# A change to a kernel

A Trainium2 kernel in Tile for eight cores. Each change is traced through the code before it is run; then its result is given, and at the end why.

## The inputs

From the reference program:

~~~python
D_MODEL = 2048
BATCH = 1
SEQ = 256
DEPTH = 2
HEAD_DIM = 128
N_Q_HEADS = 8
N_KV_HEADS = 2
GQA_GROUP = N_Q_HEADS // N_KV_HEADS
N_MEM_HEADS = 4
MEM_TOKENS = 256
SGU_GROUPS = 4
SGU_CHUNK = 128
Q_BLOCK = 128
GRID_W = 64
ROPE_THETA = 10000.0
N_BRANCH = 3
EPS = 1e-6
D_FF = -(-8 * D_MODEL // (3 * 256)) * 256
SGU_WIDTH = SGU_GROUPS * HEAD_DIM
Q_WIDTH = N_Q_HEADS * HEAD_DIM
KV_WIDTH = N_KV_HEADS * HEAD_DIM
MEM_WIDTH = N_MEM_HEADS * HEAD_DIM
GATE_WIDTH = N_BRANCH * D_MODEL
IN_WIDTH = 2 * SGU_WIDTH + Q_WIDTH + 2 * KV_WIDTH + MEM_WIDTH + GATE_WIDTH
SPLIT_IDX = [2 * SGU_WIDTH,
             2 * SGU_WIDTH + Q_WIDTH,
             2 * SGU_WIDTH + Q_WIDTH + KV_WIDTH,
             2 * SGU_WIDTH + Q_WIDTH + 2 * KV_WIDTH,
             2 * SGU_WIDTH + Q_WIDTH + 2 * KV_WIDTH + MEM_WIDTH]
kernel_name = "hybrid_gated_sgu_gqa_memxattn_encoder"
_drawn_inputs = setup_float32
def setup_float32(seed: int = 0) -> dict:
    key = jax.random.key(0)
    ks = jax.random.split(key, 24)
    f32 = jnp.float32
    def nrm(k, shape, fan_in):
        return jax.random.normal(k, shape, f32) * (fan_in ** -0.5)
    def gain(k, shape):
        return 1.0 + 0.05 * jax.random.normal(k, shape, f32)
    L = DEPTH
    return {
        "x": jax.random.normal(ks[0], (BATCH, SEQ, D_MODEL), f32),
        "mem": jax.random.normal(ks[1], (BATCH, MEM_TOKENS, D_MODEL), f32),
        "norm_mix": gain(ks[2], (L, D_MODEL)),
        "w_in": nrm(ks[3], (L, D_MODEL, IN_WIDTH), D_MODEL),
        "gate_b": 0.01 * jax.random.normal(ks[4], (L, N_BRANCH, D_MODEL), f32),
        "sgu_norm": gain(ks[5], (L, HEAD_DIM)),
        "sgu_w": nrm(ks[6], (L, SGU_GROUPS, SGU_CHUNK, SGU_CHUNK), SGU_CHUNK),
        "sgu_b": 1.0 + 0.05 * jax.random.normal(ks[7], (L, SGU_GROUPS, SGU_CHUNK), f32),
        "q_norm": gain(ks[8], (L, HEAD_DIM)),
        "k_norm": gain(ks[9], (L, HEAD_DIM)),
        "mem_norm": gain(ks[10], (L, D_MODEL)),
        "w_mem_kv": nrm(ks[11], (L, D_MODEL, 2 * MEM_WIDTH), D_MODEL),
        "mq_norm": gain(ks[12], (L, HEAD_DIM)),
        "mk_norm": gain(ks[13], (L, HEAD_DIM)),
        "w_br_sgu": nrm(ks[14], (L, SGU_WIDTH, D_MODEL), SGU_WIDTH),
        "w_br_attn": nrm(ks[15], (L, Q_WIDTH, D_MODEL), Q_WIDTH),
        "w_br_mem": nrm(ks[16], (L, MEM_WIDTH, D_MODEL), MEM_WIDTH),
        "w_out": nrm(ks[17], (L, D_MODEL, D_MODEL), D_MODEL),
        "norm_ffn": gain(ks[18], (L, D_MODEL)),
        "w_gate_up": nrm(ks[19], (L, D_MODEL, 2 * D_FF), D_MODEL),
        "w_down": nrm(ks[20], (L, D_FF, D_MODEL), D_FF),
    }
def setup_float32(seed=0):
    import zlib
    import numpy as np
    out = dict(_drawn_inputs(seed))
    spreads = {}
    factors = {'gate_b': 8.0,
     'q_norm': 8.0,
     'k_norm': 8.0,
     'mem_norm': 8.0,
     'mq_norm': 8.0,
     'mk_norm': 8.0}
    for name, (base, spread) in spreads.items():
        noise = np.random.default_rng([zlib.crc32(name.encode()), seed]).standard_normal(out[name].shape)
        drawn = base * np.exp(spread * noise) if base else spread * noise
        out[name] = __import__('jax').numpy.asarray(drawn.astype(out[name].dtype))
    for name, factor in factors.items():
        out[name] = (out[name] * factor).astype(out[name].dtype)
    return out
def setup_inputs():
    return {k: jnp.asarray(v).astype(jnp.bfloat16) for k, v in setup_float32(0).items()}
~~~

## The kernel

This version passes the check below.

~~~python
import numpy as np
import concourse.bass as bass
from concourse import mybir
BF = mybir.dt.bfloat16
F16 = mybir.dt.float16
F32 = mybir.dt.float32
ACT = mybir.ActivationFunctionType
ALU = mybir.AluOpType
AX = mybir.AxisListType
ET = mybir.EngineType
ALL = [list(range(8))]
EPS = 1e-6
D = 2048
FS = 704
def input_shard_spec():
    a = ("core_a", "core_b", "hbm")
    return {
        "gate_b": (None, None, a),
        "norm_ffn": (None, a),
        "w_out": (None, None, a),
        "w_down": (None, a, None),
        "w_br_sgu": (None, None, a),
        "w_br_attn": (None, None, a),
        "w_br_mem": (None, None, a),
    }
def rope_consts():
    half = 64
    inv = 10000.0 ** (-np.arange(0, half, 2, dtype=np.float32) / half)
    t = np.arange(256)
    ar = (t // 64).astype(np.float32)[:, None] * inv[None, :]
    ac = (t % 64).astype(np.float32)[:, None] * inv[None, :]
    c = np.concatenate([np.cos(ar), np.cos(ar), np.cos(ac), np.cos(ac)], 1)
    s = np.concatenate([-np.sin(ar), np.sin(ar), -np.sin(ac), np.sin(ac)], 1)
    o = np.stack([c, s], 0).reshape(2, 2, 128, 128).transpose(2, 0, 1, 3)
    return np.ascontiguousarray(o.astype(np.float32))
def kernel(tc, ins, outs):
    from contextlib import ExitStack
    with ExitStack() as es:
        _body(es, tc, ins, outs)
def _body(es, tc, ins, outs):
    nc = tc.nc
    out = outs[0]
    V, S, P, T, SP = nc.vector, nc.scalar, nc.gpsimd, nc.tensor, nc.sync
    pool = es.enter_context(tc.sbuf_pool(name="sb", bufs=1))
    wp = es.enter_context(tc.sbuf_pool(name="w", bufs=1))
    tp = es.enter_context(tc.sbuf_pool(name="tmp", bufs=2))
    pp = es.enter_context(tc.psum_pool(name="ps", bufs=8))
    def ps(shape, dt=F32):
        return pp.tile(shape, dt, name="ps", tag="ps")
    def sb(shape, dt, name, bufs=None, tag=None):
        kw = {"name": name}
        if tag:
            kw["tag"] = tag
        if bufs:
            kw["bufs"] = bufs
        return tp.tile(shape, dt, **kw)
    xg = pool.tile([128, 2, 8, 256], F16, name="xg")
    x1g = pool.tile([128, 2, 8, 256], F16, name="x1g")
    yg = pool.tile([128, 2, 8, 256], F16, name="yg")
    bg = pool.tile([128, 2, 8, 256], F16, name="bg")
    rb = [pool.tile([128, 8, 256], BF, name=f"rb{b}") for b in range(2)]
    g1 = pool.tile([128, 8, 268], F16, name="g1")
    vss = pool.tile([128, 2, 3], F32, name="vss")
    sg1 = pool.tile([128, 8, 2], F32, name="sg1")
    sg2 = pool.tile([128, 8, 2], F32, name="sg2")
    res = pool.tile([128, 2, 256], F32, name="res")
    ygb = yg[:].bitcast(BF)
    ident = pool.tile([128, 128], BF, name="ident")
    identh = pool.tile([128, 128], F16, name="identh")
    identf = pool.tile([128, 128], F32, name="identf")
    onesf = pool.tile([128, 128], F32, name="onesf")
    onesb = pool.tile([128, 2], BF, name="onesb")
    vecs = pool.tile([52, 128], BF, name="vecs")
    vec0 = pool.tile([16, 128], BF, name="vec0")
    vt = pool.tile([128, 68], F32, name="vt")
    rope = sb([128, 2, 2, 128], F32, "rope", bufs=1, tag="ape")
    shared = [xg[:], x1g[:], yg[:], bg[:], rb[0][:], rb[1][:], g1[:],
              sg1[:], sg2[:]]
    cc = es.enter_context(tc.collective(replica_groups=ALL, shared_outs=shared, sems=32))
    sem_i = [0]
    tick = pool.tile([1, 1], F32, name="tick")
    def bcast(dst, src, pattern, kind="repeat"):
        s = cc.sems[sem_i[0]]
        sem_i[0] += 1
        inc = cc.remote_dma_broadcast_einops(dst, src, remote_sem=s, **{kind: pattern})
        cc.wait_inc(s, inc, acquire=[dst])
    es.enter_context(tc.manual_schedule(engines={ET.PE, ET.SP, ET.DVE, ET.Activation, ET.Pool}))
    wq = []
    free = [True]
    hold = []
    def sync_dep(a, b, why):
        tc.add_manual_dep(a.ins, b.ins.name,
                          mybir.DependencyInfo(mybir.DependencyClass.Sync, mybir.DependencyReason.DATA), reason=why)
    def wdma(dst, src):
        d = SP.dma_start(out=dst, in_=src)
        if len(wq) >= 3 and not free[0]:
            sync_dep(d, wq[-3], "dma window")
        while hold:
            sync_dep(d, hold.pop(), "exchange first")
        wq.append(d)
        return d
    W = {}
    def load_small(l, parts=(0, 1, 2, 3), bs=(0, 1)):
        wi = ins["w_in"][l].rearrange("(r b p) n -> p b r n", b=2, p=128)
        if ("s", l) not in W:
            W["s", l] = [wp.tile([128, 8, 384], BF, name=f"ws{b}") for b in range(2)]
        sl = ((0, 0, 64), (64, 512, 64), (128, 2048, 128), (256, 1024, 128))
        for b in bs:
            for o, c0, n in [sl[i] for i in parts]:
                wdma(W["s", l][b][:, :, o:o + n], wi[:, b, :, bass.ds(pid * n + c0, n)])
    def load_mem(l):
        wm = ins["w_mem_kv"][l].rearrange("(k p) n -> p k n", p=128)
        t = W["m", l] = wp.tile([128, 16, 256], BF, name="wm")
        wdma(t[:, :, 0:128], wm[:, :, bass.ds((pid // 2) * 128, 128)])
        wdma(t[:, :, 128:192], wm[:, :, bass.ds(pid * 64 + 512, 64)])
    def load_gates(l, pieces=range(6)):
        wi = ins["w_in"][l].rearrange("(r b p) n -> p b r n", b=2, p=128)
        for i in pieces:
            b, br = i // 3, i % 3
            if True:
                t = wp.tile([128, 8, 256], BF, name="wg", tag="wbig", bufs=8)
                wdma(t[:], wi[:, b, :, bass.ds(pid * 256 + 3072 + br * 2048, 256)])
                W["g", l, b, br] = t
    def load_br(l, parts=(0, 1)):
        if 0 in parts:
            t = wp.tile([128, 8, 256], BF, name="wbsm")
            wdma(t[0:64], ins["w_br_sgu"][l].rearrange("(r p) n -> p r n", p=64))
            wdma(t[64:128], ins["w_br_mem"][l].rearrange("(r p) n -> p r n", p=64))
            W["bsm", l] = t
        if 1 in parts:
            t = wp.tile([128, 8, 256], BF, name="wba")
            wdma(t[:], ins["w_br_attn"][l].rearrange("(r p) n -> p r n", p=128))
            W["ba", l] = t
    def load_out(l, bs=(0, 1)):
        wo = ins["w_out"][l].rearrange("(r b p) n -> p b r n", b=2, p=128)
        for b in bs:
            t = wp.tile([128, 8, 256], BF, name=f"wo{b}")
            wdma(t[:], wo[:, b])
            W["o", l, b] = t
    def load_gu(l, pieces):
        wu = ins["w_gate_up"][l].rearrange("(r b p) n -> p b r n", b=2, p=128)
        for i in pieces:
            b, h = i // 4, i % 4
            if True:
                t = wp.tile([128, 2, 2 * FS], BF, name="wu", tag="wbig", bufs=8)
                R2 = slice(2 * h, 2 * h + 2)
                wdma(t[:, :, 0:FS], wu[:, b, R2, bass.ds(pid * FS, FS)])
                wdma(t[:, :, FS + 64:2 * FS], wu[:, b, R2, bass.ds(pid * FS + 5632, FS - 64)])
                SP.dma_start(out=t[:, :, FS:FS + 64], in_=wu[:, b, R2, bass.ds(pid * FS + 5632 + FS - 64, 64)])
                W["u", l, b, h] = t
    def load_down(l):
        wd = ins["w_down"][l]
        for j in range(5):
            t = wp.tile([128, 2048], BF, name=f"wd{j}")
            wdma(t[:], wd[j * 128:j * 128 + 128])
            W["d", l, j] = t
        t = wp.tile([128, 2, 512], BF, name="wd5")
        v = wd[640:704].rearrange("p (q i c) -> i p q c", i=2, c=512)
        for i in range(2):
            wdma(t[64 * i:64 * i + 64], v[i])
        W["d", l, 5] = t
    xs = [wp.tile([128, 8, 256], BF, name=n)[:].rearrange("p r t -> p (r t)") for n in ("wbsm", "wba")]
    ms = [wp.tile([128, 8, 256], BF, name=n)[:].rearrange("p r t -> p (r t)") for n in ("wo0", "wo1")]
    xown = sb([128, 2, 256], BF, "xown", bufs=1, tag="ysb")
    mown = sb([128, 2, 256], BF, "mown", bufs=1, tag="sqd")
    xr = ins["x"].rearrange("b (c p) d -> p (b c) d", p=128)
    mr = ins["mem"].rearrange("b (c p) d -> p (b c) d", p=128)
    wdma(xs[0], xr[:, 0])
    wdma(xs[1], xr[:, 1])
    SP.dma_start(out=vec0[:], in_=ins["norm_mix"][0].rearrange("(k p) -> k p", p=128))
    pid = nc.partition_id()
    S.dma_start(out=vecs[0:32], in_=ins["mem_norm"].rearrange("l (k p) -> (l k) p", p=128))
    S.dma_start(out=vecs[32:34], in_=ins["norm_mix"][1][bass.ds(pid * 256, 256)].rearrange("(k p) -> k p", p=128))
    S.dma_start(out=vecs[34:38], in_=ins["norm_ffn"].rearrange("l (k p) -> (l k) p", p=128))
    S.dma_start(out=vecs[38:50], in_=ins["gate_b"].rearrange("l x (k p) -> (l x k) p", p=128))
    S.dma_start(out=vecs[50:52], in_=ins["sgu_b"][:, bass.ds(pid // 2, 1), :].rearrange("l o p -> (l o) p"))
    rc = nc.inline_tensor(rope_consts(), name="ropeconst")
    gq = sb([128, 4, 2, 128], BF, "gq", bufs=1, tag="mpe")
    gsg = pool.tile([128, 2, 64], BF, name="gsg")
    swr = sb([128, 2, 128], BF, "swr", bufs=1, tag="vsel")
    load_small(0, (0, 1, 2))
    free[0] = False
    load_gates(0, [0])
    for i, nm in enumerate(("q_norm", "k_norm", "mq_norm", "mk_norm")):
        SP.dma_start(out=gq[:, i], in_=ins[nm][:, :].partition_broadcast(128))
    SP.dma_start(out=mown[:], in_=ins["mem"][:, :, bass.ds(pid * 256, 256)].rearrange("b (c p) d -> p (b c) d", p=128))
    SP.dma_start(out=rope[:], in_=rc[:, :, :, :])
    load_small(0, (3,))
    SP.dma_start(out=gsg[:],
                 in_=ins["sgu_norm"][:, bass.ds((pid % 2) * 64, 64)].partition_broadcast(128))
    SP.dma_start(out=swr[:], in_=ins["sgu_w"][:, bass.ds(pid // 2, 1), :, :].rearrange("l o p q -> p (l o) q"))
    load_gates(0, [1])
    wdma(ms[0], mr[:, 0])
    wdma(ms[1], mr[:, 1])
    load_mem(0)
    load_gates(0, [2, 3, 4, 5])
    load_br(0)
    mhalf = pool.tile([128, 2], F32, name="mhalf")
    V.memset(mhalf[:], -0.5)
    V.memset(onesf[:], 1.0)
    V.memset(onesb[:], 1.0)
    P.memset(identf[:], 0.0)
    P.affine_select(out=identf[:], in_=identf[:], compare_op=ALU.not_equal, fill=1.0, base=0,
                    pattern=[[-1, 128]], channel_multiplier=1)
    V.tensor_copy(ident[:], identf[:])
    V.tensor_copy(identh[:], identf[:])
    mh6 = pool.tile([128, 6], F32, name="mh6")
    V.memset(mh6[:], -0.5)
    def rstd_from(dst, ss, n, m=1.0):
        w = dst.shape[-1]
        P.tensor_scalar(dst, ss, m / n, EPS * m, ALU.mult, ALU.add)
        P.tensor_tensor(dst, dst, mh6[:, 0:w], ALU.pow)
    pv0 = ps([128, 1024], BF)
    T.transpose(pv0[:, 0:16], vec0[:], ident[0:16, 0:16])
    V.tensor_copy(vt[:, 0:16], pv0[:, 0:16])
    gl = sb([128, 1], F32, "gl", bufs=1)
    def act_table(fn):
        S.activation(gl[:], mhalf[:, 0:1], fn)
    act_table(ACT.Gelu)
    for c in range(2):
        P.tensor_copy(xown[:, c, :], xs[c][:, bass.ds(pid * 256, 256)])
    warm = ps([128, 256])
    for k4 in range(4):
        t = ps([128, 4, 256], BF)
        for j in range(4):
            for c in range(2):
                T.transpose(t[:, j, c * 128:(c + 1) * 128], xs[c][:, (k4 * 4 + j) * 128:(k4 * 4 + j + 1) * 128], ident[:])
        for j in range(4):
            k = k4 * 4 + j
            if j < 3:
                V.tensor_scalar(xg[:, k % 2, k // 2, :], t[:, j, :], vt[:, k:k + 1], None, ALU.mult)
            else:
                S.activation(xg[:, k % 2, k // 2, :], t[:, j, :], ACT.Copy, scale=vt[:, k:k + 1])
    junk = yg[:, 0].rearrange("p r t -> p (r t)")
    ssq = pool.tile([128, 2], F32, name="ssq")
    rs = pool.tile([128, 2], F32, name="rs")
    for c in range(2):
        S.activation(junk, xs[c], ACT.Square, accum_out=ssq[:, c:c + 1])
    rstd_from(rs[:], ssq[:], D)
    for i in range(14):
        T.matmul(warm[:], ident[:], xs[0][:, 0:256], start=True, stop=True)
    tabs = [pool.tile([128, 4, 2, 128], F16, name=f"tab{l}") for l in range(2)]
    gmm = pool.tile([128, 2, 128], F32, name="gmm")
    gsf = pool.tile([128, 2, 64], F32, name="gsf")
    swT = pool.tile([128, 2, 128], BF, name="swT")
    def late_prep():
        pv = ps([128, 1024], BF)
        T.transpose(pv[:, 0:52], vecs[:], ident[0:52, 0:52])
        V.tensor_copy(vt[:, 16:68], pv[:, 0:52])
        t = ps([128, 4, 256], BF)
        for b in range(2):
            for c in range(2):
                T.transpose(t[:, b, c * 128:(c + 1) * 128], xown[:, c, b * 128:(b + 1) * 128], ident[:])
        V.tensor_copy(res[:], t[:, 0:2, :])
        t = ps([128, 1024], BF)
        for l in range(2):
            T.transpose(t[:, l * 128:(l + 1) * 128], swr[:, l, :], ident[:])
        V.tensor_copy(swT[:], t[:, 0:256].rearrange("p (l q) -> p l q", l=2))
        V.tensor_scalar(gsf[:], gsg[:], 128 ** 0.5, None, ALU.mult)
        P.tensor_tensor(gmm[:], gq[:, 2], gq[:, 3], ALU.mult)
    def rope_tabs(E, l):
        tab = tabs[l]
        for i in range(2):
            g = gq[:, i, l, :]
            gb = g.unsqueeze(1).broadcast_to([128, 2, 128])
            E.tensor_tensor(tab[:, 2 * i], rope[:, 0], gb, ALU.mult)
            gv = g.rearrange("p (h s d) -> p h s d", h=2, s=2)
            for c in range(2):
                tv = tab[:, 2 * i + 1, c, :].rearrange("p (h s d) -> p h s d", h=2, s=2)
                rv = rope[:, 1, c, :].rearrange("p (h s d) -> p h s d", h=2, s=2)
                for x in range(2):
                    E.tensor_tensor(tv[:, :, x, :], rv[:, :, x, :], gv[:, :, 1 - x, :], ALU.mult)
    memT = pool.tile([128, 16, 256], BF, name="memT")
    mssq = pool.tile([128, 2], F32, name="mssq")
    rsm = pool.tile([128, 2], F32, name="rsm")
    def mem_prep():
        ts = []
        for k4 in range(4):
            t = ps([128, 4, 256], BF)
            for j in range(4):
                for c in range(2):
                    T.transpose(t[:, j, c * 128:(c + 1) * 128], ms[c][:, (k4 * 4 + j) * 128:(k4 * 4 + j + 1) * 128], ident[:])
            ts.append(t)
        return ts
    memT0 = yg[:].rearrange("p b r t -> p (b r) t")
    def mem_copy0(ts, k4):
        for j in range(4):
            k = k4 * 4 + j
            if j < 2:
                V.tensor_scalar(memT0[:, k, :], ts[k4][:, j, :], vt[:, 16 + k:17 + k], None, ALU.mult)
            else:
                S.activation(memT0[:, k, :], ts[k4][:, j, :], ACT.Copy, scale=vt[:, 16 + k:17 + k])
    def mem_copy(ts, k4):
        if k4 % 2:
            S.activation(memT[:, k4 * 4:k4 * 4 + 4, :], ts[k4][:], ACT.Copy)
        else:
            V.tensor_copy(memT[:, k4 * 4:k4 * 4 + 4, :], ts[k4][:])
    MK = {}
    outw = []
    tick_a1 = []
    MKT = {}
    MKS = {}
    def mem_scale(E, l, hs=(0, 1)):
        wm = W["m", l]
        for h in hs:
            k = slice(h * 8, h * 8 + 8)
            E.tensor_tensor(wm[:, k, 0:192].bitcast(F16), wm[:, k, 0:192],
                            vt[:, 16 + 16 * l + 8 * h:24 + 16 * l + 8 * h].unsqueeze(2).broadcast_to([128, 8, 192]), ALU.mult)
    def mem_kv(l):
        wms = W["m", l][:].bitcast(F16) if l else W["m", l]
        mT = memT if l else memT0
        t = ps([128, 2, 192])
        def mm(k, c):
            T.matmul(t[:, c, :], mT[:, k, c * 128:(c + 1) * 128], wms[:, k, 0:192], start=(k == 0 and c == 0),
                     stop=(k == 15 and c == 1))
        return t, [lambda k=k, c=c: mm(k, c) for k in range(16) for c in range(2)]
    def mem_evac(l, t):
        mks = sb([128, 2, 128], F32, "mksel", bufs=1)
        mvo = pool.tile([128, 2, 64], F16, name=f"mvo{l}")
        for c in range(2):
            V.tensor_scalar(mks[:, c, :], t[:, c, 0:128], rsm[:, c:c + 1], None, ALU.mult)
        for c in range(2):
            V.tensor_scalar(mvo[:, c, :], t[:, c, 128:192], rsm[:, c:c + 1], None, ALU.mult)
        MK[l] = mvo
        return mks
    def mk_prep1(mksel):
        st = sb([128, 2], F32, "mkst")
        jk = sb([128, 128], BF, "jk")
        for c in range(2):
            S.activation(jk[:], mksel[:, c, :], ACT.Square, accum_out=st[:, c:c + 1])
        rstd_from(st[:], st[:], 128)
        return mksel, st
    def mk_prep2(l, mksel, st):
        mkn = sb([128, 2, 128], F32, "mkn", bufs=1)
        t = ps([128, 512], F32)
        for c in range(2):
            V.scalar_tensor_tensor(mkn[:, c, :], mksel[:, c, :], st[:, c:c + 1], gmm[:, l, :], ALU.mult, ALU.mult)
            T.transpose(t[:, c * 128:(c + 1) * 128], mkn[:, c, :], identf[:])
        return t
    def mk_prep3(t):
        mkT = sb([128, 2, 256], F16, "mkT", bufs=1)
        V.tensor_copy(mkT[:, 0, :], t[:, 0:256])
        V.tensor_tensor(mkT[:, 1, :], t[:, 0:256], mkT[:, 0, :], ALU.subtract)
        return mkT
    def make_rsbc(rs_, E=V):
        t = ps([128, 2, 128])
        for c in range(2):
            dg = sb([128, 128], F32, "dg", bufs=2)
            E.tensor_scalar(dg[:], identf[:], rs_[:, c:c + 1], None, ALU.mult)
            T.matmul(t[:, c, :], onesf[:], dg[:], start=True, stop=True)
        o = sb([128, 256], F32, "rsbc")
        return o, lambda: S.activation(o[:], t[:].rearrange("p c t -> p (c t)"), ACT.Copy)
    def softmax_exp(scores, scale, pref):
        nb = sb([128, 2], F32, pref + "nb")
        mx = sb([128, 2], F32, pref + "mx")
        pe = [sb([128, 256], F16, f"{pref}pe{c}", bufs=1) for c in range(2)]
        sm = [sb([128, 1], F32, f"{pref}sm{c}") for c in range(2)]
        for c in range(2):
            V.reduce_max(mx[:, c:c + 1], scores[c][:], axis=AX.X)
            V.scalar_tensor_tensor(nb[:, c:c + 1], mx[:, c:c + 1], -1.0, scale[:, c:c + 1], ALU.mult, ALU.mult)
            S.activation(pe[c][:], scores[c][:], ACT.Exp, bias=nb[:, c:c + 1], scale=scale[:, c:c + 1],
                         accum_out=sm[c][:])
        return pe, sm
    def softmax_T(pe, sm, pref, mid=None):
        t = [ps([128, 256]) for _ in range(2)]
        for c in range(2):
            dg = sb([128, 128], F16, "dgs", bufs=4)
            rc_ = sb([128, 1], F32, pref + f"rc{c}")
            V.reciprocal(rc_[:], sm[c][:])
            V.tensor_scalar(dg[:], identh[:], rc_[:], None, ALU.mult)
            for kc in range(2):
                T.matmul(t[kc][:, c * 128:(c + 1) * 128], pe[c][:, kc * 128:(kc + 1) * 128], dg[:],
                         start=True, stop=True)
            if c == 0 and mid:
                mid()
        pt = [sb([128, 256], F16, pref + f"pt{kc}", bufs=1) for kc in range(2)]
        V.tensor_copy(pt[0][:], t[0][:])
        S.activation(pt[1][:], t[1][:], ACT.Copy)
        return pt
    def make_gates(l):
        psg = {}
        def gate_mm(b):
            for br in range(3):
                for R in range(8):
                    for blk in range(2):
                        def f(b=b, br=br, R=R, blk=blk):
                            if br not in psg:
                                psg[br] = ps([128, 2, 256])
                            T.matmul(psg[br][:, blk, :], W["g", l, b, br][:, R, blk * 128:(blk + 1) * 128],
                                     xg[:, b, R, :], start=(b == 0 and R == 0 and blk == 0),
                                     stop=(b == 1 and R == 7 and blk == 1))
                        yield f
        q = list(gate_mm(0)) + list(gate_mm(1))
        def pump(n):
            for _ in range(n):
                if q:
                    q.pop(0)()
        return psg, pump
    def layer(l, rs, chunk, filler, pre=None):
        tab = tabs[l]
        psg, pump = G[l]
        psA = pre[0] if pre else [ps([128, 384]) for _ in range(2)]
        def small(b, cols=((0, 384),), hook=None):
            for c0, c1 in cols:
                for c in range(2):
                    for R in range(8 if c == 0 and b == 0 and pre else 0, 8):
                        T.matmul(psA[c][:, c0:c1], xg[:, b, R, c * 128:(c + 1) * 128], W["s", l][b][:, R, c0:c1],
                                 start=(b == 0 and R == 0), stop=(b == 1 and R == 7 and c1 == 384))
                    if c == 0 and hook:
                        hook()
        def small_k(c0, c1):
            if True:
                for k in range(16):
                    for c in range(2):
                        T.matmul(psA[c][:, c0:c1], xg[:, k % 2, k // 2, c * 128:(c + 1) * 128],
                                 W["s", l][k % 2][:, k // 2, c0:c1], start=(k == 0), stop=(k == 15))
        r2 = lambda x: x[:].rearrange("p c (r d) -> p r c d", r=2)
        qv = lambda x: x.rearrange("p c (h s d) -> p (c h) s d", h=2, s=2)
        def rope_ops(dst, z, ti, pref):
            ra = sb([128, 2, 128], F16, "ra", bufs=2)
            rb_ = sb([128, 2, 128], F16, "rbt", bufs=2)
            V.tensor_tensor(ra[:], z[:], tab[:, ti], ALU.mult)
            for i in range(2):
                V.tensor_tensor(qv(rb_[:])[:, :, i, :], qv(z[:])[:, :, 1 - i, :], qv(tab[:, ti + 1])[:, :, i, :], ALU.mult)
            V.tensor_tensor(dst[:], ra[:], rb_[:], ALU.add)
        if l == 0:
            small_k(0, 256)
            rsb = rs
        else:
            mkp = mk_prep1(MKS[1])
            pump(8)
            small(0, hook=rs[0])
            rsb = rs[1]()
            pump(4)
            small(1, ((0, 256), (256, 384)))
        sendt = sb([128, 268], F16, "send", bufs=1)
        send = sendt[:, 0:256].rearrange("p (c d) -> p c d", c=2)
        uv = sb([128, 2, 128], F16, "uv", bufs=1)
        jk = sb([128, 256], BF, "jk")
        jv = sb([128, 128], BF, "jv")
        if l == 0:
            for c in range(2):
                S.activation(jk[:], mown[:, c, :], ACT.Square, accum_out=vss[:, c, 2:3])
        for c in range(2):
            S.activation(uv[:, c, :], psA[c][:, 0:128], ACT.Gelu, scale=rsb[:, c:c + 1])
            V.tensor_scalar(send[:, c, 0:128], psA[c][:, 128:256], rsb[:, c:c + 1], None, ALU.mult)
            V.scalar_tensor_tensor(jv[:], send[:, c, 0:128], 1.0, send[:, c, 0:128], ALU.mult, ALU.mult,
                                   accum_out=vss[:, c, 1:2])
            S.activation(jk[:, 0:64], uv[:, c, 64:128], ACT.Square, accum_out=vss[:, c, 0:1])
        sv = sendt[:, 256:268].bitcast(BF).rearrange("p (c j n) -> p c j n", n=2, j=3)
        V.tensor_copy(sv[:, :, :, 0], vss[:])
        V.tensor_tensor(sv[:, :, :, 1], vss[:], sv[:, :, :, 0], ALU.subtract)
        bcast(g1[:], sendt[:], "R p d -> S p R d")
        chunk("g1")
        if l == 0:
            pump(16)
            late_prep()
            small_k(256, 384)
        else:
            pump(16)
        zq = sb([128, 2, 128], F16, "zq", bufs=1)
        qss = sb([128, 2], F32, "qss", bufs=1)
        for c in range(2):
            S.activation(zq[:, c, :], psA[c][:, 256:384], ACT.Copy, scale=rsb[:, c:c + 1])
        qr = sb([128, 2, 128], F16, "qr", bufs=1)
        rope_ops(qr, zq, 0, "q")
        for c in range(2):
            S.activation(jk[:, 0:128], psA[c][:, 256:384], ACT.Square, scale=rsb[:, c:c + 1], accum_out=qss[:, c:c + 1])
        qs = sb([128, 2], F32, "qs", bufs=1)
        act_table(ACT.Exp)
        t = ps([128, 1024], F16)
        for c in range(2):
            T.transpose(t[:, c * 128:(c + 1) * 128], qr[:, c, :], identh[:])
        qT = sb([128, 256], F16, "qT", bufs=1)
        S.activation(qT[:], t[:, 0:256], ACT.Copy)
        if l == 0:
            pump(10)
        else:
            pump(6)
            mkt = mk_prep2(1, *mkp)
            pump(4)
        vsel = sb([128, 2, 128], F16, "vsel", bufs=1)
        qsel = sb([128, 2, 128], F16, "qsel", bufs=1)
        ss6 = sb([128, 6], F32, "ss6", bufs=1)
        kst, mst, sst = ss6[:, 0:2], ss6[:, 2:4], ss6[:, 4:6]
        kslot, qslot = bass.ds(pid // 4, 1), bass.ds(pid // 2 + 4, 1)
        def gstat(dst, sel, j):
            V.tensor_reduce(dst, g1[:, sel, 256:268].bitcast(BF).rearrange("p r (c j n) -> p c j r n", n=2, j=3)[:, :, j],
                            axis=AX.XY, op=ALU.add)
        def slot(sel):
            return g1[:, sel, 0:256].rearrange("p r (c d) -> p (r c) d", c=2)
        gstat(kst, kslot, 1)
        V.tensor_single_scalar(kst, kst, 128 * EPS, ALU.add)
        P.tensor_tensor(kst, kst, mh6[:, 0:2], ALU.pow)
        V.tensor_copy(qsel[:], slot(qslot))
        rstd_from(qs[:], qss[:], 128)
        gstat(mst, qslot, 1)
        gstat(sst, bass.ds((pid // 2) * 2, 2), 0)
        rstd_from(ss6[:, 2:6], ss6[:, 2:6], 128, 128.0)
        P.tensor_copy(vsel[:], slot(bass.ds(pid // 4 + 2, 1)))
        if l == 0:
            gstat(rsm[:], slice(0, 8), 2)
            rstd_from(rsm[:], rsm[:], D)
        t = ps([128, 1024], F16)
        for c in range(2):
            T.transpose(t[:, c * 128:(c + 1) * 128], qsel[:, c, :], identh[:])
        mqT = sb([128, 256], F16, "mqT", bufs=1)
        S.activation(mqT[:], t[:, 0:256], ACT.Copy)
        kr = sb([128, 2, 128], F16, "kr", bufs=1)
        rope_ops(kr, slot(kslot), 2, "k")
        if l == 1:
            pump(5)
        t = ps([128, 2, 128])
        for c in range(2):
            dk = sb([128, 128], F16, "dgs", bufs=4)
            V.tensor_scalar(dk[:], identh[:], kst[:, c:c + 1], None, ALU.mult)
            T.matmul(t[:, c, :], kr[:, c, :], dk[:], start=True, stop=True)
        kT = sb([128, 256], F16, "kT", bufs=1)
        V.tensor_copy(kT[:], t[:].rearrange("p c t -> p (c t)"))
        if l == 0:
            pump(6)
        else:
            MKT[1] = mk_prep3(mkt)
            pump(4)
        sc = [ps([128, 256]) for _ in range(2)]
        for c in range(2):
            T.matmul(sc[c][:], qT[:, c * 128:(c + 1) * 128], kT[:], start=True, stop=True)
        def mem_scores():
            smc = [ps([128, 256]) for _ in range(2)]
            for c in range(2):
                for i in range(2):
                    T.matmul(smc[c][:], mqT[:, c * 128:(c + 1) * 128], MKT[l][:, i, :], start=(i == 0), stop=(i == 1))
            return smc
        if l == 1:
            smc = mem_scores()
        pea, sma = softmax_exp(sc, qs[:], "a")
        if l == 1:
            pem, smm = softmax_exp(smc, mst, "m")
        vh = sb([128, 2, 64], F16, "vh", bufs=1)
        for c in range(2):
            V.scalar_tensor_tensor(vh[:, c, :], uv[:, c, 64:128], sst[:, c:c + 1], gsf[:, l, :], ALU.mult, ALU.mult)
        if l == 1:
            pump(7)
        pta = softmax_T(pea, sma, "a", (lambda: pump(3)) if l else None)
        t2 = ps([128, 2, 64])
        for c in range(2):
            T.matmul(t2[:, c, :], swT[:, l, :], vh[:, c, :], start=True, stop=True)
        ysb = sb([128, 2, 256], F16, "ysb", bufs=1)
        if l == 0:
            mts = mem_prep()
            for k4 in range(4):
                mem_copy0(mts, k4)
        else:
            pump(5)
        t = ps([128, 256])
        for kc in range(2):
            T.matmul(t[:], vsel[:, kc, :], pta[kc][:], start=(kc == 0), stop=(kc == 1))
        if l == 1:
            ptm = softmax_T(pem, smm, "m")
        S.activation(ysb[:, 0, :], t[:], ACT.Copy)
        bcast(bg[:, 0], ysb[:, 0, :], "R p t -> S p R t")
        chunk("bg0")
        ysg = sb([128, 2, 64], F16, "ysg", bufs=1)
        for c in range(2):
            V.scalar_tensor_tensor(ysg[:, c, :], t2[:, c, :], vt[:, 66 + l:67 + l], uv[:, c, 0:64], ALU.add, ALU.mult)
        if l == 0:
            for k4 in range(4):
                mem_copy(mts, k4)
            tmk, mms = mem_kv(0)
            for f in mms:
                f()
            mkp = mk_prep1(mem_evac(0, tmk))
            pump(16)
            mkt = mk_prep2(0, *mkp)
            MKT[0] = mk_prep3(mkt)
            pump(8)
            smc = mem_scores()
            pem, smm = softmax_exp(smc, mst, "m")
            pump(16)
            ptm = softmax_T(pem, smm, "m")
        pump(4)
        ty = ps([128, 1024], F16)
        for c in range(2):
            T.transpose(ty[0:64, c * 128:(c + 1) * 128], ysg[:, c, :], identh[:])
        V.tensor_copy(ysb[0:64, 1, :], ty[0:64, 0:256])
        t = ps([128, 256])
        for kc in range(2):
            T.matmul(t[64:128, :], MK[l][:, kc, :], ptm[kc][:], start=(kc == 0), stop=(kc == 1))
        S.activation(ysb[64:128, 1, :], t[64:128, :], ACT.Copy)
        bcast(bg[:, 1], ysb[:, 1, :], "R p t -> S p R t")
        chunk("bg")
        rsbc, rsbc_evac = make_rsbc(rsb)
        rsbc_evac()
        pump(96)
        gt = {}
        hb = sb([128, 6], F32, "hb", bufs=1)
        V.tensor_single_scalar(hb[:], vt[:, 54 + 6 * l:60 + 6 * l], 0.5, ALU.mult)
        for br in (1, 0, 2):
            tt = sb([128, 2, 256], F16, "gtt", bufs=2)
            V.tensor_tensor(tt[:], psg[br][:], rsbc[:].unsqueeze(1).broadcast_to([128, 2, 256]), ALU.mult)
            g = sb([128, 2, 256], F16, f"gt{br}", bufs=1)
            for blk in range(2):
                S.activation(g[:, blk, :], tt[:, blk, :], ACT.Tanh, bias=hb[:, 2 * br + blk:2 * br + blk + 1], scale=0.5)
            gt[br] = g
        ysend = sb([128, 2, 256], F16, "ysend", bufs=1)
        for blk in range(2):
            pa = ps([128, 256])
            for R in range(8):
                T.matmul(pa[:], W["ba", l][:, R, blk * 128:(blk + 1) * 128], bg[:, 0, R, :], start=(R == 0), stop=(R == 7))
            psg_ = ps([128, 256])
            pm_ = ps([128, 256])
            cs = slice(blk * 128, (blk + 1) * 128)
            for R in range(8):
                T.matmul(psg_[:], W["bsm", l][0:64, R, cs], bg[0:64, 1, R, :], start=(R == 0), stop=(R == 7))
                T.matmul(pm_[:], W["bsm", l][64:128, R, cs], bg[64:128, 1, R, :], start=(R == 0), stop=(R == 7))
            ta = sb([128, 256], F16, "ta", bufs=6, tag="f1")
            tb = sb([128, 256], F16, "tb", bufs=6, tag="f1")
            td = sb([128, 256], F16, "td", bufs=6, tag="f1")
            V.scalar_tensor_tensor(ta[:], gt[1][:, blk, :], 1.0, pa[:], ALU.add, ALU.mult)
            V.scalar_tensor_tensor(tb[:], gt[0][:, blk, :], 1.0, psg_[:], ALU.add, ALU.mult)
            V.tensor_tensor(ta[:], ta[:], tb[:], ALU.add)
            V.scalar_tensor_tensor(td[:], gt[2][:, blk, :], 1.0, pm_[:], ALU.add, ALU.mult)
            V.tensor_tensor(ysend[:, blk, :], ta[:], td[:], ALU.add)
            bcast(yg[:, blk], ysend[:, blk, :], "R p t -> S p R t")
        chunk("yg")
        filler(0)
        po = [ps([128, 256]) for _ in range(2)]
        x1s = sb([128, 2, 256], F16, "x1s", bufs=1, tag="xsd")
        sq = sb([128, 2, 256], BF, "sq", bufs=1, tag="sqd")
        for blk in range(2):
            for R in range(8):
                T.matmul(po[blk][:], W["o", l, 0][:, R, blk * 128:(blk + 1) * 128], yg[:, 0, R, :], start=(R == 0), stop=False)
        for blk in range(2):
            for R in range(8):
                T.matmul(po[blk][:], W["o", l, 1][:, R, blk * 128:(blk + 1) * 128], yg[:, 1, R, :], start=False, stop=(R == 7))
            V.scalar_tensor_tensor(res[:, blk, :], po[blk][:], 0.5, res[:, blk, :], ALU.mult, ALU.add)
            V.tensor_scalar(x1s[:, blk, :], res[:, blk, :], vt[:, 50 + 2 * l + blk:51 + 2 * l + blk], None, ALU.mult)
            bcast(x1g[:, blk], x1s[:, blk, :], "R p t -> S p R t")
            S.activation(sq[:, blk, :], res[:, blk, :], ACT.Square)
        filler(1)
        chunk("x1")
        return sq
    def stat_bcast(sq, dst):
        t = ps([128, 2, 2])
        for c in range(2):
            for blk in range(2):
                T.matmul(t[:, c, 0:1], sq[:, blk, c * 128:(c + 1) * 128], onesb[:, 0:1], start=(blk == 0), stop=(blk == 1))
        st = sb([128, 2], F32, "stt")
        V.tensor_copy(st[:], t[:, :, 0])
        bcast(dst[:], st[:], "R p c -> S p R c")
    def stat_rs(src):
        r = sb([128, 2], F32, "rstot")
        V.tensor_reduce(r[:], src[:].rearrange("p r c -> p c r"), axis=AX.X, op=ALU.add)
        rstd_from(r[:], r[:], D)
        return r
    def ffn(l, sq, chunk, mid):
        pairs = [ps([128, 2, 256]) for _ in range(5)]
        tail = ps([128, 256])
        def gu(j, b, R):
            w = W["u", l, b, R // 2][:, R % 2]
            if j < 5:
                for ab in range(2):
                    c0 = ab * (FS + 64) + j * 128
                    T.matmul(pairs[j][:, ab, :], w[:, c0:c0 + 128], x1g[:, b, R, :],
                             start=(b == 0 and R == 0 and ab == 0), stop=(b == 1 and R == 7 and ab == 1))
            else:
                T.matmul(tail[:], w[:, 640:768], x1g[:, b, R, :], start=(b == 0 and R == 0), stop=(b == 1 and R == 7))
        for h in range(4):
            for j in range(6):
                for R in range(2 * h, 2 * h + 2):
                    gu(j, 0, R)
            if h == 0:
                stat_bcast(sq, sg1)
                rs1 = stat_rs(sg1)
            if h == 2:
                rb1, rb1_evac = make_rsbc(rs1)
                rb1_evac()
                mid()
        hs = {}
        for j in (5, 0, 1, 2, 3, 4):
            for R in range(2):
                gu(j, 1, R)
        for j in (5, 0, 1, 2, 3, 4):
            for R in range(2, 8):
                gu(j, 1, R)
            n = 128 if j < 5 else 64
            pa = pairs[j][:, 0, :] if j < 5 else tail[0:64, :]
            pb = pairs[j][:, 1, :] if j < 5 else tail[64:128, :]
            t1 = sb([128, 256], F16, "t1", bufs=6, tag="f1")
            th = sb([128, 256], F16, "th", bufs=6, tag="f1")
            t2 = sb([128, 256], F16, "t2", bufs=6, tag="f1")
            h = sb([128, 256], BF, f"h{j}", bufs=1)
            V.tensor_tensor(t1[0:n], pa, rb1[0:n], ALU.mult)
            S.activation(th[0:n], t1[0:n], ACT.Tanh, scale=0.5)
            V.scalar_tensor_tensor(t2[0:n], pb, 0.5, rb1[0:n] if j < 5 else rb1[64:128], ALU.mult, ALU.mult)
            V.scalar_tensor_tensor(t1[0:n], th[0:n], 1.0, t1[0:n], ALU.add, ALU.mult)
            (V if j >= 3 and j < 5 else P).tensor_tensor(h[0:n], t1[0:n], t2[0:n], ALU.mult)
            if j == 5:
                V.tensor_copy(h[64:128], h[0:64])
            hs[j] = h
        x2s = sb([128, 2, 256], F16 if l == 0 else BF, "x2s", bufs=1, tag="xsd")
        sq2 = sb([128, 2, 256], BF, "sq2", bufs=1, tag="sqd")
        def down(b, Rps, hook=None):
            ts = {Rp: ps([128, 2, 256]) for Rp in Rps}
            def mm(Rp, i, j):
                d0 = (4 * Rp + 2 * i + b) * 128
                if j < 5:
                    w, hh = W["d", l, j][:, d0:d0 + 128], hs[j][:]
                else:
                    hf = slice(64 * (Rp % 2), 64 * (Rp % 2) + 64)
                    w, hh = W["d", l, 5][hf, Rp // 2, i * 256 + b * 128:i * 256 + b * 128 + 128], hs[5][hf]
                T.matmul(ts[Rp][:, i, :], w, hh, start=(j == 0 and i == 0), stop=(j == 4 and i == 1))
            for Rp in Rps:
                for i in range(2):
                    for j in (0, 1, 2):
                        mm(Rp, i, j)
                if hook and Rp == Rps[0]:
                    hook()
            for i in range(2):
                for Rp in Rps:
                    mm(Rp, i, 5)
            for Rp in Rps:
                for i in range(2):
                    for j in (3, 4):
                        mm(Rp, i, j)
                if Rp == 3 and b == 1:
                    S.activation(ygb[:, b, 6, :], ts[Rp][:, 0, :], ACT.Copy)
                    V.tensor_copy(ygb[:, b, 7, :], ts[Rp][:, 1, :])
                elif Rp % 2:
                    V.tensor_copy(ygb[:, b, 2 * Rp:2 * Rp + 2, :], ts[Rp][:])
                else:
                    S.activation(ygb[:, b, 2 * Rp:2 * Rp + 2, :], ts[Rp][:], ACT.Copy)
        def fold(b):
            if l == 0:
                t = ps([128, 256])
                for R in range(8):
                    T.matmul(t[:], ident[:], rb[b][:, R, :], start=(R == 0), stop=(R == 7))
                V.tensor_tensor(res[:, b, :], t[:], res[:, b, :], ALU.add)
                V.tensor_scalar(x2s[:, b, :], res[:, b, :], vt[:, 48 + b:49 + b], None, ALU.mult)
                bcast(xg[:, b], x2s[:, b, :], "R p t -> S p R t")
                S.activation(sq2[:, b, :], res[:, b, :], ACT.Square)
                return
            tt = [ps([128, 128]) for _ in range(2)]
            for c in range(2):
                cs = slice(c * 128, (c + 1) * 128)
                T.matmul(tt[c][:], res[:, b, cs], identf[:], start=True, stop=False)
            for c in range(2):
                cs = slice(c * 128, (c + 1) * 128)
                for R in range(8):
                    T.matmul(tt[c][:], rb[b][:, R, cs], ident[:], start=False, stop=(R == 7))
            fin = x2s[:, b, :].rearrange("p (c d) -> p c d", c=2)
            fv = xg[:, b].bitcast(BF).rearrange("p r (c d) -> p c r d", c=2)
            ov = out[0].rearrange("(c p) (r b d) -> b c p r d", p=128, b=2, d=128)
            for c in range(2):
                V.tensor_copy(fin[:, c], tt[c][:])
                bcast(fv[:, c], fin[:, c], "R p d -> S p R d")
            for c in range(2):
                if b == 0 and c == 1:
                    outw.append(lambda: SP.dma_start(out=ov[0, 1], in_=fv[:, 1]))
                else:
                    SP.dma_start(out=ov[b, c], in_=fv[:, c])
        if l == 0:
            act_table(ACT.Gelu)
        down(0, (0, 1))
        down(0, (2, 3))
        bcast(rb[0][:], ygb[:, 0], "R p S t -> S p R t", kind="rearrange")
        chunk("a0")
        def f0():
            fold(0)
            chunk("f0")
        down(1, (0, 1))
        if l == 1:
            f0()
        down(1, (2, 3), f0 if l == 0 else None)
        if l == 0:
            bcast(rb[1][:], ygb[:, 1], "R p S t -> S p R t", kind="rearrange")
        else:
            for c in range(2):
                cs = slice(c * 128, (c + 1) * 128)
                bcast(rb[1][:, :, cs], ygb[:, 1, :, cs], "R p S t -> S p R t", kind="rearrange")
        chunk("a1")
        fold(1)
        chunk("f1")
        return sq2
    rope_tabs(V, 0)
    def chunk0(w):
        hold.append(P.memset(tick[:], 0.0))
        if w in ("g1", "bg0"):
            hold.clear()
        elif w == "bg":
            load_mem(1)
            mem_scale(P, 1, (0,))
            load_out(0)
        elif w == "yg":
            mem_scale(P, 1, (1,))
            load_gu(0, [0])
        elif w == "x1":
            load_gu(0, range(1, 8))
            load_down(0)
            load_small(1)
            load_gates(1, [0, 1, 2, 3])
        elif w == "a0":
            pass
        elif w == "a1":
            load_gates(1, [4])
            for f in m1[1][24:]:
                f()
            MKS[1] = mem_evac(1, m1[0])
            psA = [ps([128, 384]) for _ in range(2)]
            for R in range(8):
                T.matmul(psA[0][:], xg[:, 0, R, 0:128], W["s", 1][0][:, R, :], start=(R == 0), stop=False)
            pre1.append(psA)
    def chunk1(w):
        tk = P.memset(tick[:], 0.0)
        if w == "a1":
            sync_dep(outw[0](), tk, "exchange first")
            return
        hold.append(tk)
        if w == "g1":
            load_gates(1, [5])
            load_br(1)
            load_out(1)
        elif w == "bg":
            load_gu(1, [0, 1])
        elif w == "yg":
            load_gu(1, [2])
        elif w == "x1":
            load_gu(1, range(3, 8))
            load_down(1)
    m1 = []
    G = [make_gates(0), make_gates(1)]
    pre1 = []
    def fill0(i):
        if i == 0:
            m1.extend(mem_kv(1))
            for f in m1[1][:16]:
                f()
        else:
            for f in m1[1][16:24]:
                f()
    def mid0():
        rope_tabs(P, 1)
    def none(*a):
        pass
    sq = layer(0, rs, chunk0, fill0)
    sq2 = ffn(0, sq, chunk0, mid0)
    def stat_l1():
        stat_bcast(sq2, sg2)
        hold.append(P.memset(tick[:], 0.0))
    rs_l1 = (stat_l1, lambda: stat_rs(sg2))
    sq = layer(1, rs_l1, chunk1, none, pre1)
    ffn(1, sq, chunk1, none)
~~~

## The check

Each version is built for the chip and then run in the instruction-level simulator with its race detector on. The run must end, and the outputs must be finite and agree with the reference within bounds. A version can fail by a data race, a semaphore race, a deadlock, NaN or inf, wrong values, a read of memory that it has not written, or a refusal by the build. The simulator fills memory that was never written with NaN and refuses most reads of bytes that still belong to an earlier tile. Tile gives a tile its slot at its first write; tiles of one tag take their slots in the order in which the code first writes them, while other ready work may be reordered; a deadlock over slots is found when the kernel is built.

## Change 1, to the kernel above

~~~diff
--- before.py
+++ after.py
@@ -180,7 +180,7 @@
     swr = sb([128, 2, 128], BF, "swr", bufs=1, tag="vsel")
     load_small(0, (0, 1, 2))
     free[0] = False
-    load_gates(0, [0])
+    load_gates(0, [0, 1])
     for i, nm in enumerate(("q_norm", "k_norm", "mq_norm", "mk_norm")):
         SP.dma_start(out=gq[:, i], in_=ins[nm][:, :].partition_broadcast(128))
     SP.dma_start(out=mown[:], in_=ins["mem"][:, :, bass.ds(pid * 256, 256)].rearrange("b (c p) d -> p (b c) d", p=128))
@@ -189,11 +189,11 @@
     SP.dma_start(out=gsg[:],
                  in_=ins["sgu_norm"][:, bass.ds((pid % 2) * 64, 64)].partition_broadcast(128))
     SP.dma_start(out=swr[:], in_=ins["sgu_w"][:, bass.ds(pid // 2, 1), :, :].rearrange("l o p q -> p (l o) q"))
-    load_gates(0, [1])
+    load_gates(0, [2])
     wdma(ms[0], mr[:, 0])
     wdma(ms[1], mr[:, 1])
     load_mem(0)
-    load_gates(0, [2, 3, 4, 5])
+    load_gates(0, [3, 4, 5])
     load_br(0)
     mhalf = pool.tile([128, 2], F32, name="mhalf")
     V.memset(mhalf[:], -0.5)
@@ -453,7 +453,7 @@
         bcast(g1[:], sendt[:], "R p d -> S p R d")
         chunk("g1")
         if l == 0:
-            pump(16)
+            pump(32)
             late_prep()
             small_k(256, 384)
         else:
@@ -474,7 +474,7 @@
         qT = sb([128, 256], F16, "qT", bufs=1)
         S.activation(qT[:], t[:, 0:256], ACT.Copy)
         if l == 0:
-            pump(10)
+            pump(6)
         else:
             pump(6)
             mkt = mk_prep2(1, *mkp)
@@ -518,7 +518,7 @@
         kT = sb([128, 256], F16, "kT", bufs=1)
         V.tensor_copy(kT[:], t[:].rearrange("p c t -> p (c t)"))
         if l == 0:
-            pump(6)
+            pump(5)
         else:
             MKT[1] = mk_prep3(mkt)
             pump(4)
@@ -539,7 +539,10 @@
         vh = sb([128, 2, 64], F16, "vh", bufs=1)
         for c in range(2):
             V.scalar_tensor_tensor(vh[:, c, :], uv[:, c, 64:128], sst[:, c:c + 1], gsf[:, l, :], ALU.mult, ALU.mult)
-        if l == 1:
+        if l == 0:
+            pump(5)
+            mts = mem_prep()
+        else:
             pump(7)
         pta = softmax_T(pea, sma, "a", (lambda: pump(3)) if l else None)
         t2 = ps([128, 2, 64])
@@ -547,7 +550,6 @@
             T.matmul(t2[:, c, :], swT[:, l, :], vh[:, c, :], start=True, stop=True)
         ysb = sb([128, 2, 256], F16, "ysb", bufs=1)
         if l == 0:
-            mts = mem_prep()
             for k4 in range(4):
                 mem_copy0(mts, k4)
         else:
@@ -569,6 +571,7 @@
             tmk, mms = mem_kv(0)
             for f in mms:
                 f()
+            chunk("mkv")
             mkp = mk_prep1(mem_evac(0, tmk))
             pump(16)
             mkt = mk_prep2(0, *mkp)
@@ -787,8 +790,10 @@
         hold.append(P.memset(tick[:], 0.0))
         if w in ("g1", "bg0"):
             hold.clear()
+        elif w == "mkv":
+            hold.clear()
+            load_mem(1)
         elif w == "bg":
-            load_mem(1)
             mem_scale(P, 1, (0,))
             load_out(0)
         elif w == "yg":
~~~

### Trace

1. The hunks in order.
 - `load_gates(0, [0, 1])`, `[2]`, `[3, 4, 5]`: the same six gate tiles under tag `wbig` (8 slots), with pieces 1 and 2 loaded earlier on the SP queue.
 - `pump(16)` becomes `pump(32)` after `chunk("g1")`: gate matmuls into `psg`, tag `ps`, and reads of `W["g",0,0,1]`.
 - `pump(10)` becomes `pump(6)` and `pump(6)` becomes `pump(5)`: the same queue.
 - `pump(5)` and `mts = mem_prep()` now come before `softmax_T(pea, sma, ...)`: four `ps` tiles.
 - `mem_prep()` is removed after `ysb`; `mem_copy0` and `mem_copy` stay where they were.
 - `chunk("mkv")` is added after the `mem_kv(0)` matmuls, and `load_mem(1)` moves there from the `"bg"` arm: tile `wm`, list `hold`, tile `tick`.

2. Gate loads. Pieces 0 to 5 are all first written by `wdma` in order 0..5, before and after the change. With eight `wbig` slots, six tiles need no release. `W["g", l, b, br]` is keyed by `b, br = i // 3, i % 3`, so pieces 0, 1, 2 are (0,0), (0,1), (0,2). Each name is set before the layer is traced, so every pumped closure finds its key. The moved loads take `ms` and `wm` later in the window, which only delays them. Nothing here waits on anything later in the program.

3. Pump arithmetic, layer 0. `gate_mm(0)` yields 3 × 8 × 2 = 48 closures, 16 per `br`; `gate_mm(1)` yields 48 more.
 - `pump(32)`: closures 0..31, so `psg[0]` is made at closure 0 and `psg[1]` at closure 16.
 - `pump(6)`: closures 32..37. Closure 32 has `br` = 2, so `psg[2]` is made and first written here.
 - `pump(5)`: closures 38..42. The new `pump(5)`: closures 43..47.
 In the earlier version the counts were 16 + 10 + 6 = 32 by the same place, so only `psg[0]` and `psg[1]` existed. The third gate tile is now live before the scores. The remaining 48 closures are covered by 16 + 8 + 16 + 4 and `pump(96)`, so the sums complete.

4. When does a `psg` tile go free? Its last accesses are the closures with `b=1` and then `V.tensor_tensor(tt[:], psg[br][:], ...)`, after `pump(96)` near the end of the branch work. All three are therefore held across everything that follows up to that line.

5. Bank budget. `pp` has `bufs=8`, and all tiles share tag `ps`. `[128, 2, 256]` F32 is 2 × 256 × 4 = 2048 bytes, one bank; `[128, 4, 256]` BF is 4 × 256 × 2 = 2048 bytes, one bank; `[128, 256]` F32 is padded to one. The Trainium skill's PSUM page gives 8 banks of 2 KiB per partition, so eight tiles are the whole memory.

6. Before the softmax. `psA` (2) is finished after the Square of columns 256:384. At `late_prep`, `psA` plus `psg[0..1]` leaves four banks for three short-lived tiles, each evacuated by a DVE copy that needs only earlier work. The transposes for `qT` and `mqT`, and the `kT` product, are evacuated at once. At the score matmuls the live tiles are `psg` (3) and `sc` (2), with room to spare. `softmax_exp` reads `sc` through `V.reduce_max` and `S.activation(pe[c][:], scores[c][:], ACT.Exp, ...)`, neither of which depends on `mem_prep`.

7. Does `mem_prep` itself obtain its slots? It writes four tiles `ts[0..3]` with `T.transpose`. Three `psg` plus two `sc` leave three. The fourth needs a finished short-lived tile, at the latest `sc[0]` after its Exp. That Exp is ahead on ACT and waits only for scores already issued on PE, so the fourth tile is obtained. After the second Exp the live set is `psg` (3) and `mts` (4): seven banks, one free.

8. Next, `softmax_T(pea, sma, "a", None)`. It starts with `t = [ps([128, 256]) for _ in range(2)]`, and the PE loop runs:
 - c=0, kc=0: first write of `t[0]`. It takes the eighth bank.
 - c=0, kc=1: first write of `t[1]`. The live set is `psg` 3, `mts` 4, `t[0]` 1, which is eight. No bank is free.
 - c=1, kc=0 and kc=1: later in PE order.
 Which of the eight can be released first?

9. `t[0]` is released by `V.tensor_copy(pt[0][:], t[0][:])`, which needs the c=1, kc=0 matmul. That matmul stands behind the stalled `t[1]` write on PE. `psg` is released by step 4, far later, and its remaining matmuls are also behind on PE. `mts[k4]` is released by its last reader, `mem_copy(mts, k4)`, after `chunk("bg0")`, with `mem_copy0(mts, k4)` before it. On DVE both follow the copy of `t[0]`; on ACT they follow `S.activation(pt[1][:], t[1][:], ACT.Copy)`, which needs `t[1]`.

10. Could the order be rearranged to escape? `tc.manual_schedule(engines={ET.PE, ET.SP, ET.DVE, ET.Activation, ET.Pool})` names all five engines, so the written order is taken as the order on each. Even with reordering, `mem_copy` for all four tiles would have to overtake the softmax copies. Slots of one tag are also granted in code order, so `t[1]` precedes the later `t2` and value tile. The cycle is: the `t[1]` write waits for a slot; the slot waits for a DVE or ACT read; that read stands behind a copy that waits for PE past the `t[1]` write.

11. Was this closed in the earlier order? With `psg` at two and `mem_prep` after `softmax_T`, `softmax_T` held 2 + 2. Then `t2` (1) and `mts` (4) joined `psg` (2) for seven, once the two `t` tiles were copied out. The value product `t` made eight. The new order adds one gate tile and puts four held tiles ahead of the two transposed ones, so the count reaches nine.

12. The `"mkv"` arm. `load_mem(1)` first writes a new `wm`, after the 32 matmuls of `mem_kv(0)` have been issued. Those are the last readers of `W["m",0]`, and the tile release orders the DMA behind their completion. `hold.clear()` only drops a manual Sync dependency of the next weight DMA on the `tick` memset, whose data that DMA does not use. `mem_scale(P, 1, (0,))` at `"bg"` finds `W["m", 1]` already set. `chunk1` is never called with `"mkv"`, since the call is under `l == 0`. This part stands.

13. Weighing. The loads, the pump totals and the moved `wm` load close. The nine-tile demand on eight PSUM slots does not: it rests on fixed engine order and on tiles that nothing can free earlier, so it occurs on every schedule. The forecast is a slot deadlock at the first write of `t[1]` in layer 0's attention `softmax_T`, found while the kernel is built.

Verdict before the run: it deadlocks (chance of passing: 3 in 100).

### Result

The version deadlocked.

~~~text
concourse.bass_interp.DeadlockException: Deadlock detected!
Tile ps_571 (needed by I-577, InstMatmult from kernel.py::372) is waiting for a slot of tag 'ps' (without tag= or offset=, a tile's tag is its name) of pool 'ps' (bufs=8); all of that tag's slots are held by ps_359, ps_376, ps_460, ps_534, ps_543, ps_552, ps_561, ps_570.
Tile wm_656 (needed by I-657, InstDMACopy from kernel.py::95) is waiting for a slot of tag 'wm' (without tag= or offset=, a tile's tag is its name) of pool 'w' (bufs=1); all of that tag's slots are held by wm_182.
If the tiles on a line above must be live at the same time, raise bufs= for their tag or give some of them another tag.
Core 0, ins I-582, InstMatmult from kernel.py::372 deadlocked waiting for instruction I-577, InstMatmult from kernel.py::372 to start in instruction I-582
Core 0, ins I-583, InstMatmult from kernel.py::372 deadlocked waiting for instruction I-577, InstMatmult from kernel.py::372 to start in instruction I-583
Core 0, ins I-586, InstTensorCopy from kernel.py::377 deadlocked waiting for instruction I-582, InstMatmult from kernel.py::372 to complete in instruction I-586
Core 0, ins I-587, InstActivation from kernel.py::378 deadlocked waiting for instruction I-577, InstMatmult from kernel.py::372 to complete in instruction I-587
Core 0, ins I-587, InstActivation from kernel.py::378 deadlocked waiting for instruction I-583, InstMatmult from kernel.py::372 to complete in instruction I-587
Core 0, ins I-589, InstMatmult from kernel.py::550 deadlocked waiting for instruction I-577, InstMatmult from kernel.py::372 to start in instruction I-589
Core 0, ins I-589, InstMatmult from kernel.py::550 deadlocked waiting for instruction I-583, InstMatmult from kernel.py::372 to start in instruction I-589
Core 0, ins I-590, InstMatmult from kernel.py::550 deadlocked waiting for instruction I-589, InstMatmult from kernel.py::550 to start in instruction I-590
[cut]
~~~

## Trying a fix

Steps 8 and 9 found this: ps_571 is `t[1]`; ps_359, ps_376 and ps_460 are `psg`, ps_534, ps_543, ps_552 and ps_561 are `mts`, and ps_570 is `t[0]`. The wait of wm_656 for wm_182 only follows. One `mts` tile must be fully read before `softmax_T`.

~~~diff
--- before.py
+++ after.py
@@ -543,4 +543,6 @@
             pump(5)
             mts = mem_prep()
+            mem_copy0(mts, 0)
+            mem_copy(mts, 0)
         else:
             pump(7)
@@ -551,5 +553,5 @@
         ysb = sb([128, 2, 256], F16, "ysb", bufs=1)
         if l == 0:
-            for k4 in range(4):
+            for k4 in range(1, 4):
                 mem_copy0(mts, k4)
         else:
@@ -567,5 +569,5 @@
             V.scalar_tensor_tensor(ysg[:, c, :], t2[:, c, :], vt[:, 66 + l:67 + l], uv[:, c, 0:64], ALU.add, ALU.mult)
         if l == 0:
-            for k4 in range(4):
+            for k4 in range(1, 4):
                 mem_copy(mts, k4)
             tmk, mms = mem_kv(0)
~~~

Both readers of `mts[0]` now precede the softmax copies and need only its transposes, so `softmax_T` holds 3 + 3 + 2 = 8 slots. Afterwards `t2` and the value tile reuse the two transposed slots, again eight. The remaining copies release three slots before `mem_kv(0)` needs one, and its matmuls then release `wm`. The count is exact, with no spare slot; the risk is a hidden fault around the earlier `load_mem(1)`, which looks small. Chance of passing: 88 in 100.

The patched version passed the check.

The run confirms that freeing `mts[0]` early cures the deadlock; the patched version was not run on a chip. It keeps all the change's moves, but puts one tile's copies ahead of the softmax copies on DVE and ACT. "must be fully read" is too strong: holding back `psg[2]` gives 2 + 4 + 2 = 8. "need only its transposes" is false: `mem_copy0` also reads `vt`, written earlier.

## Why change 1 failed

A `ps` tile keeps its bank until its last reader finishes, and tag `ps` has `bufs=8`. The tiles live at a first write may therefore number eight at most, unless a reader that frees one can run without that write. In the passing kernel 16 + 10 + 6 = 32 closures made only two gate tiles, and `mem_prep()` followed `softmax_T`, whose two tiles were copied out first.

On a chip. The build stops while the instructions are being ordered, so no program exists and nothing reaches a chip.

The trace in hindsight. The forecast was right, by the real cause. Steps 8 and 9 decided it.

Step 10 is false in "`mem_copy` for all four tiles would have to overtake the softmax copies": `t[1]` needs one slot, so one `mts` tile, with its `mem_copy0` and `mem_copy`, suffices, as the patched version shows. Step 13's "tiles that nothing can free earlier" is therefore true only of the order as written. Step 7 is false in "waits only for scores already issued on PE": the Exp also reads `nb` from DVE and `qs` from Pool, but both are computed by earlier instructions, so the step's conclusion holds. The counts of steps 3, 11 and 12 hold on recounting: 48 closures, seven plus one earlier, 32 matmuls in `mem_kv(0)`.

Step 10 also inferred fixed order from `manual_schedule`; I-582 waiting for I-577 to start supports this for PE. Step 12's `wm` move stands in the patched version, and no second fault showed.

To carry over. When a change makes a tile live longer or moves a multi-tile producer ahead of another user of the same tag, count the live tiles at each first write. Where the count exceeds `bufs`, check whether every reader that could free a slot waits for that write, directly or through instructions ahead of it on its engine.
